# A change to a kernel

A Trainium2 kernel in Tile. Each change is traced through the code before it is run; then its result is given, and at the end why.

## The inputs

From the reference program:

~~~python
D_MODEL = 1024
BATCH = 1
SEQ = 256
DEPTH = 2
N_META = 16
CHUNK = 128
PAD = CHUNK
ROPE_THETA = 10000.0
EPS = 1e-6
LB_FLOOR = 1e-30
RET_HEADS = 4
RET_DK = 128
RET_DV = 256
HG_HEADS = 8
HG_DK = 128
HG_DV = 128
DA_HEADS = 8
DA_DH = 64
DA_DV = 2 * DA_DH
N_BRANCH = 3
BRANCH_WIDTH = 1024
D_FF = 2816
CONV_W = 3
Q_BLOCK = 128
MASK_VALUE = -1e30
RET_QK_W = RET_HEADS * RET_DK
RET_V_W = RET_HEADS * RET_DV
HG_K_W = HG_HEADS * HG_DK
HG_V_W = HG_HEADS * HG_DV
DA_QK_W = DA_HEADS * 2 * DA_DH
DA_V_W = DA_HEADS * DA_DV
IN_SPLITS = (RET_QK_W, RET_QK_W, RET_V_W, RET_V_W, HG_K_W, HG_K_W, HG_V_W, HG_V_W, DA_QK_W, DA_QK_W, DA_V_W, N_BRANCH * D_MODEL)
IN_WIDTH = sum(IN_SPLITS)
F32 = jnp.float32
MLA_HEADS = 4
MLA_Q_RANK = 256
MLA_KV_RANK = 128
MLA_NOPE = 64
MLA_ROPE = 32
MLA_V = 64
CONV_WIDTH = 256
CONV_K = 3
DSA_HEADS = 4
DSA_HEAD_DIM = 64
IDX_HEADS = 8
IDX_DIM = 32
DSA_TOPK_MAX = 256
GLA_HEADS = 4
GLA_DK = 32
GLA_DV = 64
GLA_GATE_RANK = 16
GLA_TAU = 16.0
def setup_inputs(seed=0):
    out = dict(first_inputs(seed))
    for name, value in second_inputs(seed + 1).items():
        if name != "x":
            out[name + "_2"] = value
    return out
def setup_inputs(seed=0):
    import zlib
    import numpy as np
    out = dict(_drawn_inputs(seed))
    spreads = {}
    factors = {'mla_q_norm_g_2': 6.956, 'mla_kv_norm_g_2': 3.991, 'gla_b_gate_2': 2.868}
    for name, (base, spread) in spreads.items():
        noise = np.random.default_rng([zlib.crc32(name.encode()), seed]).standard_normal(out[name].shape)
        drawn = base * np.exp(spread * noise) if base else spread * noise
        out[name] = __import__('jax').numpy.asarray(drawn.astype(out[name].dtype))
    for name, factor in factors.items():
        out[name] = (out[name] * factor).astype(out[name].dtype)
    return out
~~~

## The kernel

This version passes the check below. Parts that the changes do not touch are left out, as marked.

~~~python
import math
from collections import deque
from contextlib import ExitStack
import numpy as np
import concourse.bass as bass
import concourse.tile as tile
from concourse import mybir
from concourse._compat import with_exitstack
F32 = mybir.dt.float32
F32R = mybir.dt.float32r
BF16 = mybir.dt.bfloat16
U8 = mybir.dt.uint8
# ... lines 13 to 16 left out
P = 128
D = 1024
KD = D // P
SEQ = 256
NM = 16
NT = NM + SEQ
# ... lines 23 to 27 left out
LB_FLOOR = 1e-30
# ... lines 29 to 41 left out
LEVELS = (64, 32, 16, 8, 4, 2, 1)
def shape_constants():
# ... lines 44 to 48 left out
    ident = np.eye(P, dtype=f)
    q = np.arange(P)
    caus = np.where(q[None, :] <= q[:, None], 0.0, NEG).astype(f)
    same = (q[:, None] // NM) == (q[None, :] // NM)
    metam = np.where(same & (q[None, :] <= q[:, None]), 0.0, NEG).astype(f)
    a = angles(64)
    r = np.arange(P)
    cda = np.cos(a).T[r % 32]
    sda = np.sin(a).T[r % 32] * np.where((r % 64) < 32, -1.0, 1.0)[:, None]
    a = angles(128)
    cre = np.cos(a).T[r % 64]
    sre = np.sin(a).T[r % 64] * np.where(r < 64, -1.0, 1.0)[:, None]
    inv2 = (f(THETA) ** (-np.arange(16, dtype=f) / f(16))).astype(f)[r % 16]
    sg2 = np.where((r % 32) < 16, -1.0, 1.0)
    even = ((r // NM) % 2 == 0).astype(f)
    cols = np.stack([inv2, sg2, even, 1.0 - even], axis=1)
    c1 = np.concatenate([ident, caus, metam, cda, sda, cre, sre, cols], axis=1).astype(f)
    masks = []
# ... lines 67 to 73 stand in the diff
    k = np.arange(P)
    qq = np.arange(SEQ)
    gap = qq[None, :] - k[:, None]
    d0 = np.where(gap[:, None, :] >= 0, np.exp(lg[None, :, None] * np.maximum(gap, 0)[:, None, :]), 0.0) * sc
    dm = np.zeros((P, 2, SEQ))
    dmm = np.zeros((P, 64))
    for h in range(4):
        for tk in range(NM):
            dm[NM * h + tk, h % 2] = np.exp(lg[h] * (NM + qq - tk)) * sc
            for tq in range(tk, NM):
                dmm[NM * h + tk, NM * h + tq] = np.exp(lg[h] * (tq - tk)) * sc
    rc = np.concatenate([d0.reshape(P, -1), dm.reshape(P, -1), dmm], axis=1).astype(f)
    return {"c1": c1, "lm": lm, "rc": rc}
class Stream:
# ... lines 88 to 94 left out
    def _dma(self):
# ... lines 96 to 98 left out
        nk, nf, srcs, fix = self.chunks[i]
# ... lines 100 to 107 left out
    def _split(self):
# ... lines 109 to 113 left out
        nk, nf = self.chunks[i][:2]
        raw = self.raws.pop(i)
        h = self.hl_pool.tile([P, nk, nf], F32R, name="wh", tag="wh")
        l = self.hl_pool.tile([P, nk, nf], F32R, name="wl", tag="wl")
        with self.tc.high_priority(HPS):
            self.nc.scalar.activation(h, raw, AF.Copy)
            self.nc.vector.tensor_tensor(l, raw, h.bitcast(F32), ALU.subtract)
        self.parts[i] = (h, l)
        self.n_split += 1
        while self.n_dma < min(len(self.chunks), i + 1 + self.raw_bufs):
            self._dma()
    def get(self):
        i = self.n_get
        while self.n_split <= min(i + self.ahead, len(self.chunks) - 1):
            self._split()
        self.n_get += 1
# ... lines 130 to 148 stand in the diff
    V, S, T, G = nc.vector, nc.scalar, nc.tensor, nc.gpsimd
    PSUM = bass.MemoryType.PSUM
    const = ctx.enter_context(tc.tile_pool(name="const", bufs=1))
    rawp = ctx.enter_context(tc.tile_pool(name="rawp", bufs=5))
    hlp = ctx.enter_context(tc.tile_pool(name="hlp", bufs=5))
    ps_lin = ctx.enter_context(tc.tile_pool(name="ps_lin", bufs=4, space=PSUM))
    ps_mx = ctx.enter_context(tc.tile_pool(name="ps_mx", bufs=4, space=PSUM))
    pools = {"n4": 23, "n1": 7}
    def tap(name, ap):
        if taps is not None and name in taps:
            nc.sync.dma_start(taps[name], ap)
    def t4(name, dt=F32, shape=(P, 4, NT)):
        return pools["act"].tile(list(shape), dt, name=name, tag="t4", bufs=pools["n4"])
    def t1(name, dt=F32, shape=(P, 512)):
        return pools["act"].tile(list(shape), dt, name=name, tag="t1", bufs=pools["n1"])
    def sm(name, shape, dt=F32):
        return pools["act"].tile(list(shape), dt, name=name, tag="sm", bufs=16)
    def one(name, shape, dt=F32):
        return pools["act"].tile(list(shape), dt, name=name, tag=name, bufs=1)
    def psm(name, shape):
        return ps_mx.tile(list(shape), F32, name=name, tag="mx")
    tt, ts, stt = V.tensor_tensor, V.tensor_scalar, V.scalar_tensor_tensor
    b1 = ExitStack()
    pools["act"] = b1.enter_context(tc.tile_pool(name="act1", bufs=1))
    c1 = const.tile([P, 3 * P + 4 * NT + 4], F32, name="c1")
    nc.sync.dma_start(c1, a["c1"])
    ident = c1[:, 0:P]
    o0 = 3 * P
# ... lines 177 to 184 stand in the diff
    V.tensor_copy(ident_b, ident)
    caus_b = const.tile([P, P], BF16, name="caus_b")
    V.tensor_copy(caus_b, c1[:, P:2 * P])
    metam_b = const.tile([P, P], BF16, name="metam_b")
    V.tensor_copy(metam_b, c1[:, 2 * P:3 * P])
    ones = const.tile([P, 3, P], F32, name="ones")
    V.memset(ones[:, 0], 1.0 / D)
    V.memset(ones[:, 1], 1.0 / P)
    V.memset(ones[:, 2], 1.0 / 256)
    eps = const.tile([P, 1], F32, name="eps")
    V.memset(eps, EPS)
    rmask = const.tile([P, 4, NT], F32, name="rmask")
    V.memset(rmask, 1.0)
    for t0 in (0, NM, NM + P):
# ... lines 199 to 231 left out
    def add_chunks(w, k0, nk, cols, step, fix=None):
# ... lines 233 to 243 left out
    def add_unit(key, kind, w, nk, cols, fix=None):
        nf = sum(wd for _, wd in cols)
        step = max(1, 1024 // nf)
        add_chunks(w, 0, nk, cols, step, fix)
        units.setdefault(key, []).append((kind, nk, nf, -(-nk // step)))
    def add_feats(key, w, nk, c0, nf, first_k=False):
# ... lines 250 to 257 left out
    for li in range(DEPTH):
# ... lines 259 to 288 left out
    def fix_qup(raw):
        src = raw[:, :, 256:384].rearrange("p k (h c) -> p k h c", c=32)
        dst = raw[:, :, 384:512].rearrange("p k (h c) -> p k h c", c=32)
# ... lines 292 to 294 left out
    for li in range(DEPTH):
# ... lines 296 to 324 left out
    bg = Background()
    def lin(key, xs, n, evac, nbg=1, c0=0):
        idx = 0
        for kind, nk, nf, nch in units[key]:
            nft = nf // P
            if kind == "k":
                pss = [ps_lin.tile([P, 512], F32, name="lin", tag="lin") for _ in range(nft)]
                k = 0
                for _ in range(nch):
                    h, l = st.get()
                    for kk in range(h.shape[1]):
                        xh, xl = xs(k)
                        for f in range(nft):
                            hf, lf = h[:, kk, f * P:(f + 1) * P], l[:, kk, f * P:(f + 1) * P]
                            T.matmul(pss[f][:, :n], hf, xh, start=(k == 0), stop=False)
                            T.matmul(pss[f][:, :n], lf, xh, start=False, stop=False)
                            T.matmul(pss[f][:, :n], hf, xl, start=False, stop=(k == nk - 1))
                        k += 1
                for f in range(nft):
# ... lines 344 to 350 stand in the diff
                    ps = ps_lin.tile([P, 512], F32, name="lin", tag="lin")
                    k = 0
                    for h, l in chs:
                        for kk in range(h.shape[1]):
                            xh, xl = xs(k)
                            hf, lf = h[:, kk, f * P:(f + 1) * P], l[:, kk, f * P:(f + 1) * P]
                            T.matmul(ps[:, :n], hf, xh, start=(k == 0), stop=False)
                            T.matmul(ps[:, :n], lf, xh, start=False, stop=False)
                            T.matmul(ps[:, :n], hf, xl, start=False, stop=(k == nk - 1))
                            k += 1
# ... lines 361 to 372 stand in the diff
        r = pool(name + "r", shape=shape)
        S.activation(u, ms, AF.Ln, bias=eps[:shape[0]])
        S.activation(r0, u, AF.Exp, scale=-0.5)
        stt(u, ms, EPS, r0, ALU.add, ALU.mult)
        stt(u, u, -0.5, r0, ALU.mult, ALU.mult)
        stt(r, u, 1.5, r0, ALU.add, ALU.mult)
        return r
    def split(h, l, x):
        S.activation(h, x, AF.Copy)
        tt(l, x, h.bitcast(F32), ALU.subtract)
# ... lines 383 to 393 left out
        def tile(self, j, x):
            self.x.append(x)
            gc = vcol(self.g, self.gi * KD + j)
            h, l = self.raw(j)
            S.activation(h, x, AF.Identity, scale=gc)
            stt(l, x, gc, h.bitcast(F32), ALU.mult, ALU.subtract)
            if j == 0:
                S.activation(self.acc, x, AF.Square)
            else:
                sq = t1("xsq", shape=(P, self.n))
                S.activation(sq, x, AF.Square)
                tt(self.acc, self.acc, sq, ALU.add)
            if j == KD - 1:
                ms = psm("xms", (P, self.n))
                T.matmul(ms, ones[:, 0], self.acc, start=True, stop=True)
                self.R = rsqrt(ms, (P, self.n), "xr", t1)
# ... lines 410 to 442 left out
    def v_natural(vT, name):
        res = t4(name, shape=(P, 2, 4, P))
        for i in range(2):
            pt = psm("pvt", (P, 4, P))
            for h in range(4):
                T.transpose(pt[:, h], vT[:, h, NM + i * P:NM + (i + 1) * P], ident)
            S.activation(res[:, i], pt, AF.Copy)
        return res
    def mixer1(li, xp):
        R = xp.R
        xp.normalize()
        S.preload_act_table_set(LNEXP)
        if li:
# ... lines 456 to 623 stand in the diff
                finish_pair(1, g, hp, po, ones[:, 1], sg=gt[:, 2 * hp:2 * hp + 2, NM:])
                yield
        def finish_pair(b, g, hp, po, on, sg=None, gcol=None):
            o = t1("fo", shape=(P, 2, SEQ))
            S.activation(o, po, AF.Copy)
# ... lines 629 to 633 left out
            if gcol is None:
                tt(o, o, sg, ALU.mult)
# ... lines 636 to 639 left out
            dl = BL[b][g][:, 2 * hp:2 * hp + 2, NM:]
            split(dh, dl, o)
        def finish_meta(b, po, on, sg=None, gcol=None):
            o = t1("fo", shape=(P, P))
            S.activation(o, po, AF.Copy)
            sq = t1("fsq", shape=(P, P))
            tt(sq, o, o, ALU.mult)
            ms = psm("fms", (P, P))
            T.matmul(ms, on, sq, start=True, stop=True)
            r = rsqrt(ms, (P, P), "fr")
            if gcol is None:
                tt(o, o, sg, ALU.mult)
                tt(o, o, r, ALU.mult)
            else:
                stt(o, o, gcol, r, ALU.mult, ALU.mult)
            ov = o.rearrange("p (h t) -> p h t", t=NM)
# ... lines 656 to 714 stand in the diff
        nc.sync.dma_start(lp, bass.AP(tensor=lsrc.tensor, offset=lsrc.offset + li * 256, ap=[[0, P], [64, 4], [1, 64]]))
        lpr = t1("lpr", shape=(P, 2, 64))
        tt(lpr, lp.rearrange("p (a b) c -> p a b c", b=2)[:, :, 0], lp.rearrange("p (a b) c -> p a b c", b=2)[:, :, 1], ALU.mult)
        lsum = sm("lsum", (P, 2))
        V.tensor_reduce(lsum, lpr, AX.X, ALU.add)
        S.activation(lsum, lsum, AF.Exp)
        nlam = one("nlam", [P, 2], F32)
        tt(nlam[:, 0:1], lsum[:, 1:2], lsum[:, 0:1], ALU.subtract)
        ts(nlam[:, 0:1], nlam[:, 0:1], -lam_init, None, ALU.add)
        ts(nlam[:, 1:2], vcol("sub", li), 1.0 - lam_init, None, ALU.mult)
        dm = {n: one(f"dm{n}", (P, 8, NM)) for n in ("q", "k")}
        dvst = one("dvst", [P, P], F32)
        def da(g, q, k, vT):
# ... lines 728 to 730 left out
            pt = psm("pvs", (P, P))
            vm = t1("vm", shape=(P, 4, NM))
# ... lines 733 to 737 left out
            for hp in range(2):
                w = t4("daw", shape=(P, 2, n0 + n1))
                for j in range(2):
# ... lines 741 to 744 left out
                    for m in range(2):
                        r0 = 64 * m
# ... lines 747 to 760 left out
                r0 = 64 * g + 32 * hp
# ... lines 762 to 785 left out
        def da_meta():
            p = t1("dmp", shape=(P, 2, P))
            nmx, sums = sm("nmx", (P, 2)), sm("dsum", (P, 2))
            for m in range(2):
                r0 = 64 * m
                ps = psm("dps", (P, P))
                T.matmul(ps, dm["q"][r0:r0 + 64].rearrange("p h t -> p (h t)"),
                         dm["k"][r0:r0 + 64].rearrange("p h t -> p (h t)"), start=True, stop=False)
                T.matmul(ps, ident_b, metam_b, start=False, stop=True)
                V.tensor_reduce(nmx[:, m:m + 1], ps, AX.X, ALU.max, negate=True)
                S.activation(p[:, m], ps, AF.Exp, bias=nmx[:, m:m + 1], accum_out=sums[:, m:m + 1])
            V.reciprocal(sums, sums)
            ts(sums[:, 1:2], sums[:, 1:2], nlam[:, 0:1], None, ALU.mult)
            w = t1("dmw", shape=(P, P))
            ts(w, p[:, 0], sums[:, 0:1], None, ALU.mult)
            stt(w, p[:, 1], sums[:, 1:2], w, ALU.mult, ALU.add)
            pw = psm("dpw", (P, P))
            T.transpose(pw, w, ident)
            wt = t1("dmwt", shape=(P, P))
            V.tensor_copy(wt, pw)
            po = psm("dmpo", (P, P))
            T.matmul(po, dvst, wt, start=True, stop=True)
            yield
            finish_meta(2, po, ones[:, 1], gcol=nlam[:, 1:2])
            yield
        for g in range(2):
            q, k, vT = (t4(f"d{n}") for n in ("q", "k", "v"))
            lin((li, "dk", g), xp.xs, NT, lambda i, ps: rope_tile(k[:, i], ps, cda, sda, 32, 1.0), 2)
# ... lines 814 to 821 stand in the diff
        rvst = one("rvst", [64, 2, P], F32)
        rsg = one("rsg", [P, 2, 4, NM], F32)
        def ret(g, vT, gt, rcd, rcm):
            vn = v_natural(vT, "rvn")
            vm = t1("vm", shape=(P, 2, 2, NM))
            V.tensor_copy(vm, vT.rearrange("p (a b) t -> p b a t", b=2)[:, :, :, 0:NM])
            for hf in range(2):
                pt = psm("pvs", (P, P))
                T.matmul(pt[32 * g:32 * g + 32], vm[:, hf].rearrange("p a t -> p (a t)"), ident, start=True, stop=True)
                V.tensor_copy(rvst[32 * g:32 * g + 32, hf], pt[32 * g:32 * g + 32])
            yield
            kmp = t1("rkmp", shape=(P, 2, 32))
# ... lines 834 to 837 left out
            r0 = 32 * g
            for j in range(2):
                T.matmul(pm[r0:r0 + 32, j], kmp[:, j], rq[:, 2 * g + j, NM:], start=True, stop=True)
            atm = t1("ratm", shape=(P, 2, SEQ))
            tt(atm[r0:r0 + 32], pm[r0:r0 + 32], rcm[r0:r0 + 32, 0:2 * SEQ].rearrange("p (a b) -> p a b", b=SEQ), ALU.mult)
            yield
            for j in range(2):
# ... lines 845 to 848 left out
                at = t1("rat", shape=(P, 3 * P))
# ... lines 850 to 869 left out
        def ret_meta(rcm):
            ps = psm("rps", (P, 64))
            km, qm = t1("rkm", shape=(P, 4, NM)), t1("rqm", shape=(P, 4, NM))
            V.tensor_copy(km, rk[:, :, 0:NM])
            V.tensor_copy(qm, rq[:, :, 0:NM])
            T.matmul(ps[0:64], km.rearrange("p h t -> p (h t)"), qm, start=True, stop=True)
            at = t1("rat", shape=(64, 64))
            tt(at, ps[0:64], rcm[0:64, 2 * SEQ:2 * SEQ + 64], ALU.mult)
            po = psm("rpo", (P, 2, 64))
            for hf in range(2):
                T.matmul(po[:, hf], rvst[:, hf], at, start=True, stop=True)
            o = t1("fo", shape=(P, 2, 64))
            S.activation(o, po, AF.Copy)
            sq = t1("fsq", shape=(P, 2, 64))
            tt(sq, o, o, ALU.mult)
            ms = psm("fms", (P, 64))
            T.matmul(ms, ones[:, 2], sq[:, 0], start=True, stop=False)
            T.matmul(ms, ones[:, 2], sq[:, 1], start=False, stop=True)
            r = rsqrt(ms, (P, 64), "fr")
            yield
            tt(o, o, rsg.rearrange("p b h t -> p b (h t)"), ALU.mult)
            tt(o, o, r[:, None, :].to_broadcast([P, 2, 64]), ALU.mult)
            for g in range(2):
                for hf in range(2):
                    ov = o[:, hf].rearrange("p (h t) -> p h t", t=NM)[:, 2 * g:2 * g + 2]
                    dh = BH[0][g].rearrange("p (a b) t -> p a b t", b=2)[:, :, hf, 0:NM]
                    dl = BL[0][g].rearrange("p (a b) t -> p a b t", b=2)[:, :, hf, 0:NM]
                    split(dh, dl, ov)
            yield
        rcd, rcm = t4("rcd", shape=(P, 4, SEQ)), t4("rcm", shape=(P, 2 * SEQ + 64))
        nc.sync.dma_start(rcd, a["rc"][:, 0:4 * SEQ].rearrange("p (h q) -> p h q", q=SEQ))
        nc.sync.dma_start(rcm, a["rc"][:, 4 * SEQ:])
        for g in range(2):
# ... lines 903 to 915 stand in the diff
            sig = [t4("mg0"), t4("mg1")]
            def ev_g(i, ps):
                S.activation(sig[i // 4][:, i % 4], ps, AF.Copy)
                if i == KD - 1:
                    sigmoid([(t, t) for t in sig])
# ... lines 921 to 928 stand in the diff
                tap(f"b{li}{b}h{i}", BH[b][i].bitcast(F32))
            def ev_b(i, ps):
                sg, yt = sig[i // 4][:, i % 4], y[i // 4][:, i % 4]
                if bi == 0:
                    tt(yt, ps, sg, ALU.mult)
                else:
                    tt(sg, ps, sg, ALU.mult)
                    tt(yt, yt, sg, ALU.add)
                if bi == 2:
                    split(yH[i // 4][:, i % 4], yL[i // 4][:, i % 4], yt)
            lin((li, "wb", b), lambda k: (BH[b][k // 4][:, k % 4], BL[b][k // 4][:, k % 4]), NT, ev_b, 3)
        xp2 = XPrep("nffn", li, NT)
# ... lines 941 to 949 left out
    for li in range(DEPTH):
        for part in range(2):
# ... lines 952 to 957 left out
            pt = psm("pcv", (P, 88))
            T.transpose(pt, rows, ident[0:88, 0:88])
            V.tensor_copy(cvw[:, li, 88 * part:88 * part + 88], pt)
    def ffn1(li, xp, nxt, last):
        R = xp.R
# ... lines 963 to 976 left out
        for j in range(KF // 2):
            gs = {}
            def ev(i, ps):
# ... lines 980 to 989 left out
        t0 = NM if last else 0
# ... lines 991 to 1000 left out
        def tile(self, j, x):
            if j == 0:
                S.activation(self.acc, x, AF.Square)
            else:
                sq = t1("xsq", shape=(P, self.n))
                S.activation(sq, x, AF.Square)
                tt(self.acc, self.acc, sq, ALU.add)
    for li in range(DEPTH):
# ... lines 1009 to 1027 left out
    R = rsqrt(ms, (P, SEQ), "xr")
# ... lines 1029 to 1057 left out
        S.activation(cos2, r, AF.Sin, scale=-1.0, bias=hpi)
# ... lines 1059 to 1070 left out
    for li in range(DEPTH):
# ... lines 1072 to 1077 left out
    def mixer2(li, xp):
        R = xp.R
# ... lines 1080 to 1083 left out
        def rows(dst, scale=1.0):
            def ev(i, ps):
# ... lines 1086 to 1139 left out
        def indexer():
# ... lines 1141 to 1147 left out
            for h in range(8):
                r0 = 32 * (h % 4)
# ... lines 1150 to 1163 left out
            for x, dst, n in ((s0, sel0, P), (s1, sel1, N2)):
# ... lines 1165 to 1174 left out
                V.tensor_copy(dst, x)
                yield
# ... lines 1177 to 1180 left out
        def ev_b(i, ps):
            if i == 0:
                tt(ckv, ps, R, ALU.mult)
            else:
                for q in range(2):
# ... lines 1186 to 1192 stand in the diff
        tt(sq, cq, cq, ALU.mult)
        ms = psm("mms", (P, N2))
        for j in range(2):
            T.matmul(ms, ones[:, 2], sq[:, j], start=(j == 0), stop=(j == 1))
        Rq = rsqrt(ms, (P, N2), "mq")
# ... lines 1198 to 1200 left out
        T.matmul(ms, ones[:, 1], sk, start=True, stop=True)
# ... lines 1202 to 1222 left out
        sg = w2("gsig")
# ... lines 1224 to 1236 left out
        def mla():
            pt = psm("mpv", (P, 2, 2, P))
            for j in range(2):
                for i in range(2):
                    T.transpose(pt[:, i, j], vT2[:, j, i * P:(i + 1) * P], ident)
            vn = t1("mvn", shape=(P, 2, 2 * P))
            S.activation(vn, pt.rearrange("p i j c -> p i (j c)"), AF.Copy)
            yield
            def scores(h):
# ... lines 1246 to 1252 stand in the diff
                T.matmul(pt[:, i], dvT[64:128, i * P:(i + 1) * P], ident[64:128, 64:128], start=True, stop=True)
            vn = t1("dvn2", shape=(P, 2, 64))
            S.activation(vn, pt, AF.Copy)
            yield
            def scores(h):
# ... lines 1258 to 1264 stand in the diff
            z, e = t1("gz", shape=(P, N2)), t1("ge", shape=(P, N2))
            ts(z, pz, vcol("gb", li), None, ALU.add)
            stt(e, z, -1.0, z, ALU.mult, ALU.min)
            S.activation(e, e, AF.Exp)
            S.activation(e, e, AF.Ln, bias=1.0)
            stt(z, z, 0.0, e, ALU.min, ALU.subtract)
            ts(z, z, 1.0 / 16, None, ALU.mult)
            cb = t1("gcb", shape=(P, N2))
            V.tensor_tensor_scan(cb, gmask, z, 0.0, ALU.mult, ALU.add)
            pt = psm("gpv", (P, 2, 2, P))
# ... lines 1275 to 1280 left out
            at = gat
            yield
            for n, s in enumerate((1, 2, 4, 8, 16, 32, 64)):
                qb, kb = qk2[n % 2]
                d = t1("gd", shape=(P, N2))
                def vw(x):
                    return x.rearrange("p (b c) -> p b c", c=2 * s)
                nb = N2 // (2 * s)
# ... lines 1289 to 1300 left out
            qb, kb = qk2[1]
# ... lines 1302 to 1313 left out
            for hp in range(2):
                po = psm("gpo", (P, N2))
                for j in range(2):
                    h = 2 * hp + j
                    T.matmul(po[64 * j:64 * j + 64], vn[:, 0, 64 * h:64 * h + 64], at[:, h, 0:2], start=True, stop=False)
                    T.matmul(po[64 * j:64 * j + 64, P:], vn[:, 1, 64 * h:64 * h + 64], at[:, h, 2], start=False, stop=True)
                pd = psm("gpd", (P, N2))
                T.matmul(pd, bones[:, hp], prod, start=True, stop=True)
                o = t1("go", shape=(P, N2))
                tt(o, pd, gv[:, hp], ALU.mult)
# ... lines 1324 to 1326 left out
                ms = psm("gms", (P, N2))
                T.matmul(ms, bo64, s_, start=True, stop=True)
                r = rsqrt(ms, (P, N2), "gr")
                stt(o, o, vcol("gn", li), r, ALU.mult, ALU.mult)
# ... lines 1331 to 1337 stand in the diff
        tt(cx, cx, cc, ALU.mult)
        def ev_cb(i, ps):
            y = t1("cy", shape=(P, N2))
            wc = [vcol("cw", 6 * li + 2 * j + i) for j in range(3)]
            u = cx[:, i]
            ts(y, u, wc[2], None, ALU.mult)
            stt(y[:, 1:], u[:, :N2 - 1], wc[1], y[:, 1:], ALU.mult, ALU.add)
            stt(y[:, 2:], u[:, :N2 - 2], wc[0], y[:, 2:], ALU.mult, ALU.add)
            tt(y, y, ps, ALU.mult)
            split(CH[1][:, i], CL[1][:, i], y)
        lin((li, "2cb"), xp.xs, N2, ev_cb, 2)
        y = [None, None]
        for bi, b in enumerate(BR2):
            sig = [w2("mg") for _ in range(4)]
            def ev_gate(i, ps):
                S.activation(half(sig, i), ps, AF.Copy)
                if i == KD - 1:
                    sigmoid([(t, t) for t in sig])
# ... lines 1356 to 1363 stand in the diff
            def ev_br(i, ps):
                sg, yt = half(sig, i), half(y, i)
                if bi == 0:
                    tt(yt, ps, sg, ALU.mult)
                else:
                    tt(sg, ps, sg, ALU.mult)
                    tt(yt, yt, sg, ALU.add)
# ... lines 1371 to 1382 left out
    qk2 = [[con2.tile([P, N2], F32, name=f"{n}c{i}") for n in "qk"] for i in range(2)]
    for pair in qk2:
# ... lines 1385 to 1389 left out
    for t0 in (0, P):
# ... lines 1391 to 1400 left out
        def tile(self, j, x):
            if j == 0:
                S.activation(self.acc, x, AF.Square)
            else:
                sq = t1("xsq", shape=(P, N2))
                S.activation(sq, x, AF.Square)
                tt(self.acc, self.acc, sq, ALU.add)
            xg = t1("xg", shape=(P, N2))
            S.activation(xg, x, AF.Identity, scale=vcol("afin", j))
            for i in range(2):
                T.transpose(self.po[i][j // 4][:, j % 4], xg[:, i * P:(i + 1) * P], ident)
# ... lines 1412 to 1424 left out
    def ffn2(li, xp, nxt):
        R = xp.R
# ... lines 1427 to 1429 left out
        for j in range(KF // 2):
            gs = {}
            def ev(i, ps):
# ... lines 1433 to 1452 left out
    for li in range(DEPTH):
# ... lines 1454 to 1481 left out
~~~

## The check

Each version is built for the chip and then run in the instruction-level simulator with its race detector on. The run must end, and the outputs must be finite and agree with the reference within bounds. A version can fail by a data race, a semaphore race, a deadlock, NaN or inf, wrong values, a read of memory that it has not written, or a refusal by the build. The simulator fills memory that was never written with NaN and refuses most reads of bytes that still belong to an earlier tile. Tile gives a tile its slot at its first write; tiles of one tag take their slots in the order in which the code first writes them, while other ready work may be reordered; a deadlock over slots is found when the kernel is built.

## Change 1, to the kernel above

~~~diff
--- before.py
+++ after.py
@@ -67,7 +67,6 @@
     for s in LEVELS:
         blk = (q[:, None] // (2 * s)) == (q[None, :] // (2 * s))
         masks.append(blk & ((q[:, None] % (2 * s)) < s) & ((q[None, :] % (2 * s)) >= s))
-    masks.append(masks[-1] | np.eye(P, dtype=bool))
     lm = np.stack(masks, axis=1).reshape(P, -1).astype(f)
     lg = np.log1p(-np.exp2(-5.0 - np.arange(4, dtype=np.float64)))
     sc = 128.0 ** -0.5
@@ -130,19 +129,36 @@
         return self.parts.pop(i)
 class Background:
     def __init__(self):
-        self.q = deque()
-    def add(self, g):
-        self.q.append(g)
-    def step(self, n=1):
-        while n > 0 and self.q:
+        self.lanes = [deque(), deque(), deque()]
+        self.turn = 0
+        self.credit = 0.0
+    def add(self, g, lane=0, key=None):
+        self.lanes[lane].append((key, g))
+    def _one(self, lane):
+        q = self.lanes[lane]
+        while q:
             try:
-                next(self.q[0])
-                n -= 1
+                next(q[0][1])
+                return True
             except StopIteration:
-                self.q.popleft()
-    def drain(self):
-        while self.q:
-            self.step(1)
+                q.popleft()
+        return False
+    def step(self, n):
+        self.credit += n
+        while self.credit >= 1:
+            self.credit -= 1
+            for _ in self.lanes:
+                self.turn = (self.turn + 1) % len(self.lanes)
+                if self._one(self.turn):
+                    break
+            else:
+                self.credit = 0.0
+    def need(self, *keys):
+        def left():
+            return [l for l, q in enumerate(self.lanes) if any(k in keys for k, _ in q)]
+        while left():
+            for l in left():
+                self._one(l)
 @with_exitstack
 def kernel_body(ctx: ExitStack, tc: tile.TileContext, a: dict, taps=None, stop=None):
     nc = tc.nc
@@ -177,8 +193,8 @@
     cda, sda = c1[:, o0:o0 + NT], c1[:, o0 + NT:o0 + 2 * NT]
     cre, sre = c1[:, o0 + 2 * NT:o0 + 3 * NT], c1[:, o0 + 3 * NT:o0 + 4 * NT]
     ccol = c1[:, o0 + 4 * NT:]
-    lmask = const.tile([P, len(LEVELS) + 1, P], U8, name="lmask")
-    lmf = t4("lmf", shape=(P, len(LEVELS) + 1, P))
+    lmask = const.tile([P, len(LEVELS), P], U8, name="lmask")
+    lmf = t4("lmf", shape=(P, len(LEVELS), P))
     nc.sync.dma_start(lmf, a["lm"].rearrange("p (m q) -> p m q", q=P))
     V.tensor_copy(lmask, lmf)
     ident_b = const.tile([P, P], BF16, name="ident_b")
@@ -344,7 +360,7 @@
                     with tc.high_priority(HPE):
                         evac(idx, pss[f][:, :n])
                     idx += 1
-                    bg.step(nbg)
+                    bg.step(nbg * nk / KD)
             else:
                 chs = [st.get() for _ in range(nch)]
                 for f in range(nft):
@@ -361,12 +377,14 @@
                     with tc.high_priority(HPE):
                         evac(idx, ps[:, :n])
                     idx += 1
-                    bg.step(nbg)
-    def sigmoid(pairs):
-        for o, i in pairs:
-            ins = S.activation(o, i, AF.Sigmoid)
+                    bg.step(nbg * nk / KD)
+    def act_batch(ops):
+        for o, i, fn in ops:
+            ins = S.activation(o, i, fn)
         with tc.issue_after(ins.ins), tc.high_priority(HP):
             S.preload_act_table_set(LNEXP)
+    def sigmoid(pairs):
+        act_batch([(o, i, AF.Sigmoid) for o, i in pairs])
     def rsqrt(ms, shape, name, pool=t1):
         u = pool(name + "u", shape=shape)
         r0 = pool(name + "r0", shape=shape)
@@ -456,168 +474,118 @@
             h0, h1 = vcol("lb", 0, 8), vcol("lb", 8, 8)
             m = sm("lbm", (P, 8))
             tt(m, h0, h1, ALU.max)
-            d0, d1 = sm("lbd0", (P, 8)), sm("lbd1", (P, 8))
-            tt(d0, h0, m, ALU.subtract)
-            tt(d1, h1, m, ALU.subtract)
-            e0, e1 = sm("lbe0", (P, 8)), sm("lbe1", (P, 8))
-            S.activation(e0, d0, AF.Exp)
-            S.activation(e1, d1, AF.Exp)
-            tt(e0, e0, e1, ALU.add)
-            S.activation(e1, e0, AF.Ln)
-            lbt = one("lbt", [P, 3, 8], F32)
-            tt(lbt[:, 0], d0, e1, ALU.subtract)
-            tt(lbt[:, 1], d1, e1, ALU.subtract)
-            ts(lbt[:, 1], lbt[:, 1], math.log(LB_FLOOR), None, ALU.max)
-            tt(lbt[:, 2], lbt[:, 0], lbt[:, 1], ALU.subtract)
+            lbt = one("lbt", [P, 2, 8], F32)
+            for i, h in enumerate((h0, h1)):
+                tt(lbt[:, i], h, m, ALU.subtract)
+            S.activation(lbt, lbt, AF.Exp)
+            tt(m, lbt[:, 0], lbt[:, 1], ALU.add)
+            V.reciprocal(m, m)
+            for i in range(2):
+                tt(lbt[:, i], lbt[:, i], m, ALU.mult)
+            ts(lbt[:, 1], lbt[:, 1], LB_FLOOR, None, ALU.max)
         BH = {b: [None, None] for b in range(3)}
         BL = {b: [None, None] for b in range(3)}
         def new_branch(b, g):
             BH[b][g] = t4(f"bh{b}{g}", F32R)
             BL[b][g] = t4(f"bl{b}{g}", F32R)
-        hm = {n: one(f"hm{n}", (P, 8, NM)) for n in ("q", "k", "cb", "sg")}
         hvst = one("hvst", [P, P], F32)
-        qk = [[t4(f"{n}b{i}", shape=(P, 4, SEQ)) for n in "qk"] for i in range(2)]
-        for pair in qk:
-            for t in pair:
-                G.memset(t, 0.0)
-        def hgrn(g, f, q, vT, gt):
+        hmat = one("hmat", [P, P], F32)
+        G.memset(hmat, 0.0)
+        hsg = one("hsg", [P, 8, NM], F32)
+        def hgrn(g, f, k, q, vT, gt):
             hs = range(4)
-            e = t4("he")
-            ls = t4("hls")
-            S.activation(e, f, AF.Abs)
-            S.activation(e, e, AF.Exp, scale=-1.0)
-            S.activation(e, e, AF.Ln, bias=1.0)
-            stt(ls, f, 0.0, e, ALU.min, ALU.subtract)
-            stt(f, f, 0.0, e, ALU.max, ALU.add)
-            yield
-            k = t4("hk")
-            if li == 0:
-                S.activation(k, f, AF.Exp, scale=-1.0)
-                ts(f, ls, -math.log(LB_FLOOR), None, ALU.add)
-                ts(ls, ls, math.log(LB_FLOOR), None, ALU.max)
-            else:
-                for h in hs:
-                    hh = 4 * g + h
-                    S.activation(k[:, h], f[:, h], AF.Exp, scale=-1.0, bias=lbt[:, 0, hh:hh + 1])
-                for h in hs:
-                    hh = 4 * g + h
-                    ts(f[:, h], ls[:, h], lbt[:, 2, hh:hh + 1], None, ALU.add)
-                    ts(ls[:, h], ls[:, h], lbt[:, 0, hh:hh + 1], lbt[:, 1, hh:hh + 1], ALU.add, ALU.max)
-            yield
-            S.activation(e, f, AF.Abs)
-            S.activation(e, e, AF.Exp, scale=-1.0)
-            S.activation(e, e, AF.Ln, bias=1.0)
-            lf = f
-            tt(lf, ls, e, ALU.add)
-            cbt = t4("hcb")
-            V.tensor_tensor_scan(cbt.rearrange("p h t -> p (h t)"), rmask.rearrange("p h t -> p (h t)"),
-                                 lf.rearrange("p h t -> p (h t)"), 0.0, ALU.mult, ALU.add)
-            cb = cbt[:, :, NM:]
-            yield
-            V.tensor_copy(hm["cb"][:, 4 * g:4 * g + 4], cbt[:, :, 0:NM])
-            V.tensor_copy(hm["q"][:, 4 * g:4 * g + 4], q[:, :, 0:NM])
-            V.tensor_copy(hm["k"][:, 4 * g:4 * g + 4], k[:, :, 0:NM])
-            tap(f"lf{li}{g}", lf)
-            tap(f"k{li}{g}", k)
+            m0 = 64 * g
+            qf = t4("hqf")
+            tt(qf, q, f, ALU.mult)
+            at0 = t4("hat0", shape=(P, 4, SEQ))
+            at1 = t1("hat1", shape=(P, 4, P))
+            eb, ebt, o = {1: f}, t4("heb"), 0
+            for s in (2, 4, 8, 16, 32, 64, 128):
+                nb = (NT if s <= NM else SEQ) // s
+                eb[s] = ebt.rearrange("p h t -> p (h t)")[:, o:o + 4 * nb].rearrange("p (h b) -> p h b", h=4)
+                o += 4 * nb
+            def level(qx, mask):
+                km = t1("hkm", shape=(P, 4, NM))
+                S.activation(km, k[:, :, 0:NM], AF.Copy)
+                for i, dst in ((0, at0[:, :, 0:P]), (1, at1)):
+                    ps = psm("hps", (P, 4, P))
+                    sl = slice(NM + i * P, NM + i * P + P)
+                    for h in hs:
+                        T.matmul(ps[:, h], k[:, h, sl], qx[:, h, sl], start=True, stop=True)
+                    mask(dst, ps, lambda m: m[:, None, :].to_broadcast([P, 4, P]))
+                ps = psm("hps", (P, 64))
+                T.matmul(ps[m0:m0 + 64], km.rearrange("p h t -> p (h t)"), qx[:, :, 0:NM], start=True, stop=True)
+                mask(hmat[m0:m0 + 64, m0:m0 + 64], ps[m0:m0 + 64], lambda m: m[m0:m0 + 64, m0:m0 + 64])
+            def update(s):
+                o = 0 if s < NM else NM
+                e = eb[s][:, :, 1:] if s == NM else eb[s]
+                ev = e.rearrange("p h (b c) -> p h b c", c=2)
+                nb = (NT - o) // (2 * s)
+                for x, a0, c in ((k, 0, 1), (qf, s, 0)):
+                    xv = x[:, :, o:].rearrange("p h (b c) -> p h b c", c=2 * s)[:, :, :, a0:a0 + s]
+                    tt(xv, xv, ev[:, :, :, c:c + 1].to_broadcast([P, 4, nb, s]), ALU.mult)
+                tt(eb[2 * s], ev[:, :, :, 0], ev[:, :, :, 1], ALU.mult)
+            level(q, lambda dst, ps, at: tt(dst, ps, at(ident), ALU.mult))
+            yield
             vn = v_natural(vT, "hv")
-            pt = psm("pvs", (P, P))
             vm = t1("vm", shape=(P, 4, NM))
             V.tensor_copy(vm, vT[:, :, 0:NM])
-            T.matmul(pt[64 * g:64 * g + 64], vm.rearrange("p h t -> p (h t)"), ident, start=True, stop=True)
-            V.tensor_copy(hvst[64 * g:64 * g + 64], pt[64 * g:64 * g + 64])
-            yield
-            at0 = t4("hat0", shape=(P, 4, SEQ))
-            at1 = t1("hat1", shape=(P, 4, P))
-            G.memset(at0, 0.0)
-            G.memset(at1, 0.0)
-            qx, kx = q[:, :, NM:], k[:, :, NM:]
-            qb, kb = qk[0]
-            def pv2(t, s):
-                return t.rearrange("p h (b c) -> p h b c", c=2 * s)
-            eo = t4("heo", shape=(P, 2, 4, P))
-            lfo = pv2(lf[:, :, NM:], 1)[:, :, :, 1]
-            S.activation(eo[:, 0], lfo, AF.Exp)
-            S.activation(eo[:, 1], lfo, AF.Exp, scale=-1.0)
-            tt(pv2(qb, 1)[:, :, :, 1], pv2(qx, 1)[:, :, :, 1], eo[:, 0], ALU.mult)
-            tt(pv2(kb, 1)[:, :, :, 1], pv2(kx, 1)[:, :, :, 1], eo[:, 1], ALU.mult)
-            S.activation(pv2(qb, 1)[:, :, :, 0], pv2(qx, 1)[:, :, :, 0], AF.Copy)
-            S.activation(pv2(kb, 1)[:, :, :, 0], pv2(kx, 1)[:, :, :, 0], AF.Copy)
-            def small_level(qb, kb, mi):
-                for i, dst in ((0, at0[:, :, 0:P]), (1, at1)):
-                    ps = psm("hps", (P, 4, P))
-                    for h in hs:
-                        T.matmul(ps[:, h], kb[:, h, i * P:(i + 1) * P], qb[:, h, i * P:(i + 1) * P], start=True, stop=True)
-                    V.copy_predicated(dst, lmask[:, mi][:, None, :].to_broadcast([P, 4, P]), ps)
-            small_level(qb, kb, len(LEVELS))
-            yield
-            def level(s, bufs, kdst=None):
-                qb, kb = bufs
-                if kdst is None:
-                    kdst = pv2(kb, s)[:, :, :, 0:s]
-                dl = t4("hdl", shape=(P, 4, SEQ))
-                cv, d4 = pv2(cb, s), pv2(dl, s)
-                nb = SEQ // (2 * s)
-                tt(d4, cv, cv[:, :, :, s - 1:s].to_broadcast([P, 4, nb, 2 * s]), ALU.subtract)
-                S.activation(d4[:, :, :, 0:s], d4[:, :, :, 0:s], AF.Exp, scale=-1.0)
-                S.activation(d4[:, :, :, s:], d4[:, :, :, s:], AF.Exp)
-                tt(kdst, pv2(kx, s)[:, :, :, 0:s], d4[:, :, :, 0:s], ALU.mult)
-                tt(pv2(qb, s)[:, :, :, s:], pv2(qx, s)[:, :, :, s:], d4[:, :, :, s:], ALU.mult)
-            nb_i = 1
-            for s in (2, 4, 8, 16):
-                level(s, qk[nb_i % 2])
-                small_level(*qk[nb_i % 2], LEVELS.index(s))
-                nb_i += 1
+            pt = psm("pvs", (P, P))
+            T.matmul(pt[m0:m0 + 64], vm.rearrange("p h t -> p (h t)"), ident, start=True, stop=True)
+            V.tensor_copy(hvst[m0:m0 + 64], pt[m0:m0 + 64])
+            yield
+            for s in (1, 2, 4, 8):
+                level(qf, lambda dst, ps, at: V.copy_predicated(dst, at(lmask[:, LEVELS.index(s)]), ps))
                 yield
+                update(s)
+                yield
+            s = NM
+            for i, dst in ((0, at0[:, :, 0:P]), (1, at1)):
+                ps = psm("hps", (P, 4, P))
+                sl = slice(NM + i * P, NM + i * P + P)
+                for h in hs:
+                    T.matmul(ps[:, h], k[:, h, sl], qf[:, h, sl], start=True, stop=True)
+                V.copy_predicated(dst, lmask[:, LEVELS.index(s)][:, None, :].to_broadcast([P, 4, P]), ps)
+            kmp = t1("hkmp", shape=(P, 4, 32))
+            G.memset(kmp, 0.0)
+            for par in range(2):
+                V.tensor_copy(kmp.rearrange("p (a b) c -> p a b c", b=2)[:, :, par, NM * par:NM * par + NM],
+                              k[:, :, 0:NM].rearrange("p (a b) c -> p a b c", b=2)[:, :, par])
+            yield
+            update(s)
+            yield
             for s in (32, 64):
-                qb, kb = qk[nb_i % 2]
-                nb_i += 1
-                level(s, (qb, kb), kb[:, :, 0:P].rearrange("p h (b c) -> p h b c", c=s))
-                ps = psm("hps", (P, 4, P))
-                for h in hs:
-                    qv = qb[:, h].rearrange("p (b c) -> p b c", c=2 * s)[:, :, s:]
-                    T.matmul(ps[:, h], kb[:, h, 0:P], qv, start=True, stop=True)
-                for b in range(P // s):
-                    i, o = divmod(b * 2 * s, P)
-                    dst = at0 if i == 0 else at1
-                    S.activation(dst[o:o + s, :, o + s:o + 2 * s], ps[b * s:(b + 1) * s, :, b * s:(b + 1) * s], AF.Copy)
+                ps = psm("hps", (P, 2, 4, s))
+                for i in range(2):
+                    for o in range(0, P, 2 * s):
+                        t0 = NM + i * P + o
+                        for h in hs:
+                            T.matmul(ps[o:o + s, i, h], k[:, h, t0:t0 + s], qf[:, h, t0 + s:t0 + 2 * s], start=True, stop=True)
+                for i, dst in ((0, at0), (1, at1)):
+                    for o in range(0, P, 2 * s):
+                        S.activation(dst[o:o + s, :, o + s:o + 2 * s], ps[o:o + s, i], AF.Copy)
                 yield
-            qb, kb = qk[nb_i % 2]
-            for h in hs:
-                S.activation(kb[:, h, 0:P], cb[:, h, 0:P], AF.Exp, scale=-1.0, bias=cb[:, h, P - 1:P])
-            S.activation(qb, cb, AF.Exp)
-            tt(kb[:, :, 0:P], kb[:, :, 0:P], kx[:, :, 0:P], ALU.mult)
-            tt(qb, qb, qx, ALU.mult)
+                update(s)
+                yield
             ps = psm("hps", (P, 4, P))
             for h in hs:
-                T.matmul(ps[:, h], kb[:, h, 0:P], qb[:, h, P:], start=True, stop=True)
+                T.matmul(ps[:, h], k[:, h, NM:NM + P], qf[:, h, NM + P:], start=True, stop=True)
             S.activation(at0[:, :, P:], ps, AF.Copy)
             yield
-            ee = sm("hee", (P, 4))
-            S.activation(ee, cb[:, :, P - 1], AF.Exp)
-            for h in hs:
-                ts(qb[:, h, P:], qb[:, h, P:], ee[:, h:h + 1], None, ALU.mult)
-            kmp = t1("hkmp", shape=(P, 4, 32))
-            V.memset(kmp, 0.0)
-            cbm = hm["cb"][:, 4 * g:4 * g + 4]
-            km = t1("hkm", shape=(P, 4, NM))
-            tt(km, cbm, cbm[:, :, NM - 1:NM].to_broadcast([P, 4, NM]), ALU.subtract)
-            S.activation(km, km, AF.Exp, scale=-1.0)
-            for par in range(2):
-                tt(kmp.rearrange("p (a b) c -> p a b c", b=2)[:, :, par, NM * par:NM * par + NM],
-                   km.rearrange("p (a b) c -> p a b c", b=2)[:, :, par],
-                   hm["k"][:, 4 * g:4 * g + 4].rearrange("p (a b) c -> p a b c", b=2)[:, :, par], ALU.mult)
+            tt(qf[:, :, NM + P:], qf[:, :, NM + P:], eb[128][:, :, 0:1].to_broadcast([P, 4, P]), ALU.mult)
+            yield
             atm = t1("hatm", shape=(P, 2, SEQ))
             ps = psm("hpsm", (P, 2, SEQ))
             for h in hs:
-                r0 = 64 * g + 32 * (h // 2)
-                T.matmul(ps[r0:r0 + 32, h % 2], kmp[:, h], qb[:, h], start=True, stop=True)
-            S.activation(atm[64 * g:64 * g + 64], ps[64 * g:64 * g + 64], AF.Copy)
+                r0 = m0 + 32 * (h // 2)
+                T.matmul(ps[r0:r0 + 32, h % 2], kmp[:, h], qf[:, h, NM:], start=True, stop=True)
+            S.activation(atm[m0:m0 + 64], ps[m0:m0 + 64], AF.Copy)
             yield
             for hp in range(2):
                 po = psm("hpo", (P, 2, SEQ))
                 for j in range(2):
                     h = 2 * hp + j
-                    r0 = 64 * g + 32 * hp
+                    r0 = m0 + 32 * hp
                     T.matmul(po[:, j], vn[:, 0, h], at0[:, h], start=True, stop=False)
                     T.matmul(po[:, j, P:], vn[:, 1, h], at1[:, h], start=False, stop=False)
                     T.matmul(po[:, j], hvst[r0:r0 + 32], atm[r0:r0 + 32, j], start=False, stop=True)
@@ -656,59 +624,42 @@
             for g in range(2):
                 split(BH[b][g][:, :, 0:NM], BL[b][g][:, :, 0:NM], ov[:, 4 * g:4 * g + 4])
         def hgrn_meta():
-            qm, km, cbm = (hm[n].rearrange("p h t -> p (h t)") for n in ("q", "k", "cb"))
-            at = t1("hmat", shape=(P, P))
-            G.memset(at, 0.0)
-            for s in (1, 2, 4, 8):
-                d = t1("hmd", shape=(P, P))
-                q1, k1 = t1("hmq1", shape=(P, P)), t1("hmk1", shape=(P, P))
-                def vw(x):
-                    return x.rearrange("p (b c) -> p b c", c=2 * s)
-                nb = P // (2 * s)
-                tt(vw(d), vw(cbm), vw(cbm)[:, :, s - 1:s].to_broadcast([P, nb, 2 * s]), ALU.subtract)
-                if s == 1:
-                    S.activation(q1, d, AF.Exp)
-                    S.activation(k1, d, AF.Exp, scale=-1.0)
-                    tt(q1, q1, qm, ALU.mult)
-                    tt(k1, k1, km, ALU.mult)
-                else:
-                    V.tensor_copy(q1, qm)
-                    V.tensor_copy(k1, km)
-                    S.activation(vw(d)[:, :, 0:s], vw(d)[:, :, 0:s], AF.Exp, scale=-1.0)
-                    S.activation(vw(d)[:, :, s:], vw(d)[:, :, s:], AF.Exp)
-                    tt(vw(k1)[:, :, 0:s], vw(km)[:, :, 0:s], vw(d)[:, :, 0:s], ALU.mult)
-                    tt(vw(q1)[:, :, s:], vw(qm)[:, :, s:], vw(d)[:, :, s:], ALU.mult)
-                ps = psm("hmps", (P, P))
-                T.matmul(ps, k1, q1, start=True, stop=True)
-                mi = len(LEVELS) if s == 1 else LEVELS.index(s)
-                V.copy_predicated(at, lmask[:, mi], ps)
-                yield
             po = psm("hmpo", (P, P))
-            T.matmul(po, hvst, at, start=True, stop=True)
-            finish_meta(1, po, ones[:, 1], sg=hm["sg"].rearrange("p h t -> p (h t)"))
-            yield
-        def silu_inplace(gt, name):
-            sg = t4(name)
-            sigmoid([(sg, gt)])
-            tt(gt, gt, sg, ALU.mult)
-        def run_rows(key, dst, nbg=1, first=False):
+            T.matmul(po, hvst, hmat, start=True, stop=True)
+            finish_meta(1, po, ones[:, 1], sg=hsg.rearrange("p h t -> p (h t)"))
+            yield
+        def run_rows(key, dst, nbg=1, first=False, col=None):
             def ev(i, ps):
-                if first:
+                if first and col is not None:
+                    stt(dst[:, i], ps, col(i), R, ALU.mult, ALU.mult)
+                elif first:
                     tt(dst[:, i], ps, R, ALU.mult)
+                elif col is not None:
+                    S.activation(dst[:, i], ps, AF.Identity, scale=col(i))
                 else:
                     S.activation(dst[:, i], ps, AF.Copy)
             lin(key, xp.raw if first else xp.xs, NT, ev, nbg)
         for g in range(2):
             f, q, vT, gt = (t4(f"h{n}") for n in ("f", "q", "v", "g"))
             run_rows((li, "hf", g), f, first=(g == 0))
-            run_rows((li, "hq", g), q, first=(g == 0))
+            one_lb = (lambda i: lbt[:, 0, 4 * g + i:4 * g + i + 1]) if li else None
+            run_rows((li, "hq", g), q, first=(g == 0), col=one_lb)
             run_rows((li, "hi", g), vT)
             run_rows((li, "hg", g), gt)
-            silu_inplace(gt, "hsig")
-            V.tensor_copy(hm["sg"][:, 4 * g:4 * g + 4], gt[:, :, 0:NM])
+            k = t4("hk")
+            S.activation(k, f, AF.Sigmoid, scale=-1.0)
+            S.activation(f, f, AF.Sigmoid)
+            act_batch([(gt, gt, AF.Silu)])
+            if li:
+                for h in range(4):
+                    hh = 4 * g + h
+                    S.activation(f[:, h], f[:, h], AF.Identity, scale=lbt[:, 0, hh:hh + 1], bias=lbt[:, 1, hh:hh + 1])
+            else:
+                ts(f, f, LB_FLOOR, None, ALU.add)
+            V.tensor_copy(hsg[:, 4 * g:4 * g + 4], gt[:, :, 0:NM])
             new_branch(1, g)
-            bg.add(hgrn(g, f, q, vT, gt))
-        bg.add(hgrn_meta())
+            bg.add(hgrn(g, f, k, q, vT, gt), 0, ("h", g))
+        bg.add(hgrn_meta(), 0, "hm")
         lam_init = 0.8 - 0.6 * math.exp(-0.3 * li)
         lp = t1("lp", shape=(P, 4, 64))
         lsrc = a["da_lambda"]
@@ -814,8 +765,8 @@
             lin((li, "dq", g), xp.xs, NT, lambda i, ps: rope_tile(q[:, i], ps, cda, sda, 32, 0.125), 2)
             run_rows((li, "dv", g), vT, 2)
             new_branch(2, g)
-            bg.add(da(g, q, k, vT))
-        bg.add(da_meta())
+            bg.add(da(g, q, k, vT), 1, ("d", g))
+        bg.add(da_meta(), 1, "dm")
         rq, rk = t4("rq"), t4("rk")
         lin((li, "rk", 0), xp.xs, NT, lambda i, ps: rope_tile(rk[:, i], ps, cre, sre, 64, 1.0), 2)
         lin((li, "rq", 0), xp.xs, NT, lambda i, ps: rope_tile(rq[:, i], ps, cre, sre, 64, 1.0), 2)
@@ -903,13 +854,13 @@
             vT, gt = t4("rv"), t4("rg")
             run_rows((li, "rv", g), vT, 2)
             run_rows((li, "rg", g), gt, 2)
-            silu_inplace(gt, "rsig")
+            act_batch([(gt, gt, AF.Silu)])
             for j in range(2):
                 for hf in range(2):
                     V.tensor_copy(rsg[:, hf, 2 * g + j], gt[:, 2 * j + hf, 0:NM])
             new_branch(0, g)
-            bg.add(ret(g, vT, gt, rcd, rcm))
-        bg.add(ret_meta(rcm))
+            bg.add(ret(g, vT, gt, rcd, rcm), 1, ("r", g))
+        bg.add(ret_meta(rcm), 1, "rm")
         y = [None, None]
         yH, yL = [None, None], [None, None]
         for bi, b in enumerate((1, 2, 0)):
@@ -921,8 +872,8 @@
             lin((li, "mg", b), xp.xs, NT, ev_g, 3)
             if bi == 0:
                 y = [t4("y0"), t4("y1")]
+            bg.need(*{1: ("hm",), 2: ("dm",), 0: ("rm",)}[b])
             if bi == 2:
-                bg.drain()
                 yH = [t4(f"yh{i}", F32R) for i in range(2)]
                 yL = [t4(f"yl{i}", F32R) for i in range(2)]
             for i in range(2):
@@ -1186,7 +1137,7 @@
                     tt(dkr[64 * q:64 * q + 64], ps[0:64], R[0:64], ALU.mult)
                 tt(dvT[64:128], ps[64:128], R[64:128], ALU.mult)
         lin((li, "2b"), xp.raw, N2, ev_b)
-        bg.add(indexer())
+        bg.add(indexer(), 0, 'ix')
         qh, ql = w2("mqh", F32R), w2("mql", F32R)
         kh, kl = w2("mkh", F32R, 1), w2("mkl", F32R, 1)
         sq = t1("msq", shape=(P, 2, N2))
@@ -1246,7 +1197,7 @@
                 r, b = 64 * (h % 2), 32 * h
                 return [(qn[r:r + 64, h // 2], kn[r:r + 64, h // 2]), (qr[b:b + 32], krr[b:b + 32])]
             yield from attention(0, scores, caus_b, caus_b, lambda h, i: vn[:, i, 64 * h:64 * h + 64])
-        bg.add(mla())
+        bg.add(mla(), 2, 0)
         def dsa():
             pt = psm("dpv", (P, 2, 64))
             for i in range(2):
@@ -1258,7 +1209,7 @@
                 r = 64 * (h % 2)
                 return [(dq[r:r + 64, h // 2], dkr[r:r + 64])]
             yield from attention(2, scores, sel0, sel1, lambda h, i: vn[:, i])
-        bg.add(dsa())
+        bg.add(dsa(), 0, 2)
         def gla():
             pz = psm("gz", (P, N2))
             T.matmul(pz, gup[96:128, li], glw[96:128], start=True, stop=True)
@@ -1331,7 +1282,7 @@
                 tt(o, o, gr[:, hp], ALU.mult)
                 split(CH[3][:, hp], CL[3][:, hp], o)
                 yield
-        bg.add(gla())
+        bg.add(gla(), 1, 3)
         cc, cx = w2("cc"), w2("cx")
         lin((li, "2cc"), xp.xs, N2, rows(cc), 2)
         lin((li, "2cx"), xp.xs, N2, rows(cx), 2)
@@ -1356,8 +1307,8 @@
             lin((li, "2gate", b), xp.xs, N2, ev_gate, 2)
             if bi == 0:
                 y = [w2("y") for _ in range(4)]
+            bg.need(b)
             if bi == 3:
-                bg.drain()
                 yH = [w2("yh", F32R) for _ in range(4)]
                 yL = [w2("yl", F32R) for _ in range(4)]
             tap(f"c{li}{b}h", CH[b].bitcast(F32))
~~~

### Trace

1. The hunks, in order.
- `shape_constants`: the eighth mask is dropped, so `lm` becomes 7·128 columns wide.
- `Background`: three lanes, fractional credit, and `need(keys)` in place of `drain`.
- `lmask`, `lmf`: 7 masks.
- `lin`: two `bg.step(nbg * nk / KD)` calls. `act_batch` is new.
- `lbt`: `[P,2,8]`, in the probability domain.
- `hgrn`: rewritten with `qf`, `ebt`, `at0`, `at1`, `hmat`, `kmp` and PSUM tiles of tag `mx`. The `qk` buffers and the `G.memset` of `at0` and `at1` are removed.
- `hgrn_meta` reads `hmat`. `run_rows` gains `col`. `k` and `f` come from Sigmoid, the gate from Silu.
- `bg.add` calls get lanes and keys, with `bg.need` before each `wb` projection.
- Block 2: indexer and dsa on lane 0, gla on lane 1, mla on lane 2, and `bg.need(b)`.

2. Masks. `LEVELS.index(s)` for s = 1..16 gives 6..2, inside the 7 masks. The late-bound `s` in the lambda is consumed inside the same `level` call.

3. Gate arithmetic. The old code had lf = log(lb + (1−lb)·σ(f)) and k = (1−lb)·σ(−f).
- The new `f` is σ·`lbt[:,0]` + `lbt[:,1]`, with the floor kept.
- The factor (1−lb) moves onto `q` through `one_lb`. Scores are bilinear per channel, so the product q·k is unchanged.
- `qf = q*f` carries the same factor.
- For li = 0, σ + 1e-30 matches the old log-add.

4. Are `at0`, `at1` and `hmat` written before they are read?
- `level(q, ... tt(dst, ps, at(ident), ALU.mult))` writes all of `at0[:, :, 0:P]`, all of `at1`, and the block `hmat[m0:m0+64, m0:m0+64]`. Zeros land off the diagonal, because `ps` is finite.
- `at0[:, :, P:]` is written at the 128 level.
- The off-blocks of `hmat` come from `G.memset(hmat, 0.0)`.
- The `tt` has one PSUM input and one SBUF input, both starting at partition m0.

5. `ebt` sizes. The columns are 4·(136+68+34+17+8+4+2) = 1076, within 4·272 = 1088.
- `update(1)`: o = 0, nb = 136, output `eb[2]` of width 136.
- `update(8)`: nb = 17, `eb[8]` has 34 blocks, output 17.
- `update(16)`: o = 16, `eb[16][:, :, 1:]` has 16 blocks, nb = 8, output 8.
- `update(64)`: nb = 2, output 2.

6. Decay invariant. At level s, `qf[t]` holds q times the product of f from its block start to t, and `k[t']` holds the product from t'+1 to its block end.
- At s = 1, `qf` = q·f and `k` is bare, so the pair (even key, odd query) gets f_t.
- `update` multiplies first-half keys by the second block's product (c = 1) and second-half queries by the first block's product (c = 0), which restores the invariant at 2s.
- Blocks start at token 0 and NM = 16, so they align for s ≤ 16.
- After `update(8)` the meta keys are decayed to the end of the meta span, and `kmp` is copied after that. `update(16)` skips the meta tokens.
- The last `tt` with `eb[128][:, :, 0:1]` extends the second-chunk queries back to the sequence start, after the cross-chunk matmul has read them.
- Every factor is at most 1, so nothing overflows, even in masked entries.

7. Meta mask. The index is (h, t) with 16 per head, and blocks of 2s ≤ 16 never cross a head. `lmask[m0:m0+64, ·, m0:m0+64]` is therefore the right pattern. The matmul output `ps[m0:m0+64]` starts at partition 0 or 64 with M = 64.

8. The s = 32 and s = 64 levels.
- `ps` is (P,2,4,64) = 2048 B, one bank.
- Outputs go to partitions 0:32 and 64:96 for s = 32, and to 0:64 for s = 64.
- Each matmul is its own start/stop group with K = 128, so there are no row tiles. The Trainium skill's PSUM page states that `first_mm` clears bits and not data, so earlier columns survive.
- The copies read `ps[o:o+s, i]`, exactly the written partitions.

9. Does lane interleaving trace a reader before its writer?
- `hgrn_meta` follows both `hgrn` on lane 0. The `da` and `ret` generators share lane 1 in their old order, and dsa stays behind the indexer on lane 0.
- `need` now drains each branch before its `wb` projection, which is stricter than before.
- All three keys are needed, so block 1 ends with empty lanes.
- In block 2 each key 0, 2, 3 is needed if `BR2` holds them. That definition is left out.
- mla and gla may now start earlier than under the single queue. Their inputs are produced in lines left out, ahead of their `bg.add` as far as printed.

10. Slot pressure on `t4` (23 slots). Yields in `hgrn`: 1+1+8+2+4+1+1+1+2 = 21, plus any inside `finish_pair`.
- After `bg.add(hgrn(0))`, g = 1 runs four `lin` calls of 4 tiles at nbg = 1, which is 16 steps if nk = KD. So `hgrn(0)` is unfinished when g = 1's tiles are all live.
- g = 0 then holds `k`, `gt`, `qf`, `at0`, `ebt`, `vn` (6), with `BH`/`BL` written late (2). `f`, `q` and `vT` are released early.
- g = 1 holds `f`, `q`, `vT`, `gt`, `k` (5). `xp` holds perhaps 4 to 6, from lines left out.
- The `dk`, `dq`, `dv` projections give 24 steps. About 6 finish `hgrn(0)`, and most of `hgrn(1)` runs before `da(0)` is added.
- The old `hgrn` held four `qk` tiles throughout, plus `he`, `hls`, `hcb` and `hdl`, so this phase now needs fewer slots.
- Later phases hold `BH`/`BL` (up to 12), `xp`, `rq`, `rk`, `rcd`, `rcm`, `rv`, `rg` and `da` tiles. Lane 1 is serial as before and starts no later, since it no longer queues behind lane 0.
- No printed count passes 23.

11. Slot pressure on `t1` (7 slots) and `mx` (4 slots) with two or three lanes live.
- `hgrn` holds `at1`, `kmp` and `atm` across yields. `finish_pair` needs `fo`, a square and three `rsqrt` tiles, but the square is released after its matmul and `kmp` after the `hpsm` matmul. The peak is about 6 (`at1`, `atm`, `fo`, u, r0, r), falling once the last `po` is built.
- If `da(0)` holds a `t1` tile across a yield while `hgrn(1)` finishes, the count reaches 7 or more.
- At hp = 0, `at1` and `atm` are still needed for hp = 1, so `at1`, `atm`, `fo`, u, r0, r make 6, and one `da` tile makes 7, which fits. Two would not.
- The interior of `da` and of `attention` is left out.
- `da_meta` holds `po` across one yield, a single `mx` slot.
- In block 2, mla's `mvn`, gla's `gcb` and the indexer or dsa tiles are now live together. The slot count there is set in lines left out.
- A slot deadlock is possible but is not shown by any printed line.

12. Activation tables. The two Sigmoid calls and Silu precede the preload in `act_batch`. The Trainium skill's ScalarE page states that the back end places a load before every activation that needs one. Silu is a listed function.

13. Weighing. Shapes, first writes and the decay algebra close on printed lines. The riskiest new access is `copy_predicated` into `at0` and `at1` without the memset, and it is closed by the full write in `level(q, ...)`. The open risk is `t1` or `mx` exhaustion under three lanes, a deadlock found at build that depends on unseen lines. Behind it ranks a builder refusal of the five-dimensional-looking broadcasts, which have three free dimensions, like the removed `level`. The forecast is a pass with a sizeable deadlock risk.

Verdict before the run: it passes the check (chance of passing: 57 in 100).

### Result

The version passed the check.

## Why change 1 passed

A near version failed with a data race:

~~~text
PsumBankConflict: PSUM bank conflict (core 0): PE WRITE(hmpo_2499) and the earlier PE WRITE(hmpo_2499) both use PSUM bank 7, partitions 0-31, and nothing orders them: the earlier instruction is PE instruction #1411 and engine PE is only synchronized with PE instructions through #1381. PSUM collision: two Tensor Engine matmuls from different row tiles (stationary operands at SBUF partitions 0 and 64, tiling mode 64x128) write the same PSUM bank quadrant (partitions 0-127 and 0-127) without ordering. The PE array runs different row tiles of one tiling mode concurrently; on trn2 this is NRT error 1004 (PSUM_COLLISION) at 4 or more fp32 columns per matmul and silently wrong sums at 1-2 columns.
[cut]
~~~

From that version to this one:

~~~diff
--- before.py
+++ after.py
@@ -490,5 +490,6 @@
             BL[b][g] = t4(f"bl{b}{g}", F32R)
         hvst = one("hvst", [P, P], F32)
-        hmat = one("hmat", [P, 64], F32)
+        hmat = one("hmat", [P, P], F32)
+        G.memset(hmat, 0.0)
         hsg = one("hsg", [P, 8, NM], F32)
         def hgrn(g, f, k, q, vT, gt):
@@ -515,5 +516,5 @@
                 ps = psm("hps", (P, 64))
                 T.matmul(ps[m0:m0 + 64], km.rearrange("p h t -> p (h t)"), qx[:, :, 0:NM], start=True, stop=True)
-                mask(hmat[m0:m0 + 64], ps[m0:m0 + 64], lambda m: m[m0:m0 + 64, m0:m0 + 64])
+                mask(hmat[m0:m0 + 64, m0:m0 + 64], ps[m0:m0 + 64], lambda m: m[m0:m0 + 64, m0:m0 + 64])
             def update(s):
                 o = 0 if s < NM else NM
@@ -625,6 +626,5 @@
         def hgrn_meta():
             po = psm("hmpo", (P, P))
-            for m0 in (0, 64):
-                T.matmul(po[:, m0:m0 + 64], hvst[m0:m0 + 64], hmat[m0:m0 + 64], start=True, stop=True)
+            T.matmul(po, hvst, hmat, start=True, stop=True)
             finish_meta(1, po, ones[:, 1], sg=hsg.rearrange("p h t -> p (h t)"))
             yield
~~~

The easiest place to break was the meta output in `hgrn_meta`. Groups g = 0 and g = 1 leave their values and scores at partitions 0:64 and 64:128, and both results must land in one `hmpo` tile of 128 fp32 columns, 512 B, inside one bank.

The near version issued `T.matmul(po[:, m0:m0 + 64], hvst[m0:m0 + 64], hmat[m0:m0 + 64], ...)` for m0 = 0 and 64. These are the message's stationary operands at SBUF partitions 0 and 64: two row tiles writing bank 7 with nothing ordering them. Disjoint columns do not help.

The rule comes from the Trainium skill's "PSUM — Partial Sum Buffer" page, and the message agrees: different row tiles may not write one bank at the same time. At 64 columns per matmul the page gives error 1004 on the chip (not run).

This version issues one matmul over all 128 partitions, `T.matmul(po, hvst, hmat, start=True, stop=True)`, so no pair exists. It needs a block-diagonal `hmat`. The write to `hmat[m0:m0 + 64, m0:m0 + 64]` fills the two diagonal blocks, and `G.memset(hmat, 0.0)` zeroes the rest, so neither group mixes into the other's columns.

The 32-row matmuls into `hpo` avoid the same fault by their index: both j use one `r0 = m0 + 32 * hp`, and each hp gets its own tile.

The trace in hindsight. Step 4 holds, and it covers what the single matmul needs: `level(q, ...)` and `G.memset(hmat, 0.0)` close the first writes. Steps 5 and 6 recount correctly. No step tested the `hmpo` matmul for row tiles; step 8 did so only for s = 32 and 64.

Step 10, "About 6 finish `hgrn(0)`": 21 − 16 = 5, and `finish_pair` is a plain call that adds no yields.

Step 13, "five-dimensional-looking broadcasts": `[P, 4, nb, s]` has four dimensions.

Steps 9, 10 and 11 rested on left-out lines (`BR2`, `xp`, `da`, `attention`, the block 2 slot counts). The result settles the slot doubts for `t4`, `t1` and `mx`, since the build found no deadlock. It also settles the builder's acceptance of the broadcasts.

To carry over. When a change stacks groups on different partition ranges and sends their matmuls to one PSUM tile, compare the start partitions of the stationary operands and the tiling modes: different row tiles of one tiling mode writing the same PSUM bank quadrant without ordering collide even in disjoint columns. If one 128-partition matmul over a block-diagonal operand stands there instead, find the line that zeroes the off-diagonal blocks.
